# A change to a kernel

A Trainium2 kernel in raw Bass. Each change is traced through the code before it is run; then its result is given, and at the end why.

## The inputs

From the reference program:

~~~python
D_MODEL = 1024
BATCH = 1
SEQ = 256
DEPTH = 2
DEC_BATCH = 8
DEC_SEQ = 4
PAST_LEN = 2048
PAGE_SIZE = 128
N_AB_LAYERS = (DEPTH + 1) // 2
N_C_LAYERS = DEPTH // 2
H_A = 8
N_A = 64
C_A = H_A * N_A
W_LORA = 64
A_LORA = 64
G_LORA = 128
A_SHIFT_COLS = 3 * C_A + W_LORA + A_LORA + G_LORA
RWKV_GN_EPS = 64e-5
H_B = 4
DK_B = 128
DV_B = 128
C_B = H_B * DV_B
RET_CHUNK = 128
ROPE_THETA = 10000.0
RET_GN_EPS = 1e-5
AB_COLS = A_SHIFT_COLS + 2 * H_B * DK_B + 2 * C_B
H_C = 8
DK_C = 128
DV_C = 128
C_C = H_C * DV_C
CONV_W = 4
GDN_CHUNK = 64
N_QKV_C = 2 * H_C * DK_C + C_C
C_COLS = N_QKV_C + 2 * H_C + C_C
D_FF = 2816
LN_EPS = 1e-5
DEEPNORM_ALPHA = (2 * DEPTH) ** 0.25
DEEPNORM_BETA = (8 * DEPTH) ** -0.25
kernel_name = 'rwkv7_retnet_gdn_macaron_deepnorm_step'
~~~

The reference program's inputs, by name, type and shape:

~~~text
x_prompt: float32 [1, 256, 1024]
x_sample: float32 [8, 4, 1024]
state_rwkv_shift: float32 [1, 8, 1792]
state_rwkv: float32 [1, 8, 8, 64, 64]
state_ret: float32 [1, 8, 4, 128, 128]
state_gdn_conv: float32 [1, 8, 3, 3072]
state_gdn: float32 [1, 8, 8, 128, 128]
ln_g: float32 [2, 3, 1024]
ln_b: float32 [2, 3, 1024]
ffn_w_gate: float32 [2, 2, 1024, 2816]
ffn_w_up: float32 [2, 2, 1024, 2816]
ffn_w_down: float32 [2, 2, 2816, 1024]
ab_w_in: float32 [1, 1024, 3840]
ab_w_out: float32 [1, 1024, 1024]
rwkv_mu: float32 [1, 1792]
rwkv_w0: float32 [1, 512]
rwkv_w2: float32 [1, 64, 512]
rwkv_a0: float32 [1, 512]
rwkv_a2: float32 [1, 64, 512]
rwkv_g2: float32 [1, 128, 512]
rwkv_k_k: float32 [1, 512]
rwkv_k_a: float32 [1, 512]
rwkv_r_k: float32 [1, 8, 64]
rwkv_gn_g: float32 [1, 512]
rwkv_gn_b: float32 [1, 512]
ret_gn_g: float32 [1, 512]
ret_gn_b: float32 [1, 512]
gdn_w_in: float32 [1, 1024, 4112]
gdn_conv_w: float32 [1, 4, 3072]
gdn_A_log: float32 [1, 8]
gdn_dt_bias: float32 [1, 8]
gdn_norm_g: float32 [1, 128]
gdn_w_out: float32 [1, 1024, 1024]
~~~

## The kernel

This version passes the check below. Parts that the changes do not touch are left out, as marked.

~~~python
from contextlib import ExitStack
import numpy as np
import concourse.bass as bass
from concourse import mybir
F32 = mybir.dt.float32
F32R = mybir.dt.float32r
ALU = mybir.AluOpType
ACT = mybir.ActivationFunctionType
P = 128
D = 1024
DT = D // P
SEQ, DB, DS = 256, 8, 4
NS = DB * DS
T = SEQ + NS
F = 2816
FT = F // P
ALPHA = 4.0 ** 0.25
LN_EPS = 1e-5
RWKV_EPS = 64e-5
RET_EPS = 1e-5
# ... lines 21 to 33 left out
for _f, _m in ((0, None), (None, "ab"), (1, None), (2, None), (None, "gdn"), (3, None)):
    if _f is not None:
        STAGES += [(f"up{_f}", "up", 2 * FT), (f"down{_f}", "down", 2 * DT)]
    elif _m == "ab":
        STAGES += [("za", "za", ZA), ("zb", "zb", ZB), ("abo", "abo", DT)]
# ... lines 39 to 45 stand in the diff
def layout_constants():
    s = np.arange(P)[:, None]
    t = np.arange(P)[None, :]
# ... lines 49 to 52 left out
    allc["mean"] = np.full((P, P), 1.0 / D)
# ... lines 54 to 67 left out
    first = np.zeros(T, bool)
# ... lines 69 to 73 left out
    allc["eps"] = np.tile(np.array([LN_EPS, 4 * LN_EPS, RWKV_EPS, RET_EPS, 1e-6, 1.0])[None], (P, 1))
# ... lines 75 to 98 left out
    for group in (allc, ab, gd):
# ... lines 100 to 105 left out
        arrays.append(np.ascontiguousarray(np.concatenate(parts, 1)))
# ... lines 107 to 109 left out
PCOLS = {}
_at = 0
for _n, _w in (("ln_g", 48), ("ln_b", 48), ("mu", ZA), ("w0", 4), ("a0", 4), ("kk", 4), ("ka", 4), ("rk", 4),
               ("gng", 4), ("gnb", 4), ("rgg", 4), ("rgb", 4), ("conv", 4 * QKV), ("ng", 1), ("alog", 1),
               ("dtb", 1)):
# ... lines 115 to 126 stand in the diff
            for name in ("Y", "X" if l < LEVELS - 1 else "XT"):
                jobs.extend((name, tag, j, c, l) for j in range(2) for c in range(2))
    norm(0)
    jobs.extend((k, t) for k in ("lora_w", "lora_a", "gate") for t in range(4))
    jobs.extend(("l2", t) for t in range(4))
    jobs.extend(("bonus", t) for t in range(4))
    jobs.extend(("nat", j, m) for m in NAT_ORDER for j in range(3))
    jobs.extend(("gram", j, e, q) for j in range(2) for q in range(2) for e in range(2))
    jobs.extend(("MV", j, c) for j in range(2) for c in range(2))
# ... lines 136 to 138 left out
        jobs.extend((k, j, c) for k in ("OH", "QG") for c in range(2))
# ... lines 140 to 144 left out
    jobs.extend((k, t) for k in ("gnm", "gnv") for t in range(4))
# ... lines 146 to 179 left out
def bank_of(key):
    return JOBS[key] % JOB_BANKS
# ... lines 182 to 185 left out
    for name, kind, n in STAGES:
# ... lines 187 to 192 left out
TABLE, UNITS, _ = stage_table()
# ... lines 194 to 207 left out
PHASES = ["ffn0", "norm0", "ab0", "norm1", "ffn1", "norm2", "ffn2", "norm3", "gdn0", "norm4", "ffn3", "norm5"]
PHASE_STAGES = {ph: ([f"up{ph[3]}", f"down{ph[3]}"] if ph[:3] == "ffn" else []) for ph in PHASES}
PHASE_STAGES["ab0"] = ["za", "zb", "abo"]
# ... lines 211 to 216 stand in the diff
MIX_NAMES = {"blk", "id64", "rot", "cos", "sin", "rdec", "rdec4", "zeta", "zeta4", "xi", "xi4", "sel8"}
M_COLS = 25728
A_Z, A_KT, A_BATCH = 0, 0, 1152
# ... lines 220 to 228 left out
def delta_kernel(nc, a):
    ctx = ExitStack()
    with ctx:
        def sb(name, cols, dt=F32):
            return ctx.enter_context(nc.sbuf_tensor(name, [P] + list(cols), dt))
        _sems = {}
        def sem(name):
            if name not in _sems:
                _sems[name] = ctx.enter_context(nc.semaphore(name))
            return _sems[name]
        raw = [sb(f"raw{i}", [UW2]) for i in range(RAW)]
        whi = [sb(f"whi{i}", [UW2], F32R) for i in range(SPL)]
        wlo = [sb(f"wlo{i}", [UW2], F32R) for i in range(SPL)]
        x = sb("x", [DT, T])
        with ExitStack() as region:
            xhi_all = region.enter_context(nc.sbuf_tensor("xhi", [P, DT, TX], F32R))
            xlo_all = region.enter_context(nc.sbuf_tensor("xlo", [P, DT, TX], F32R))
# ... lines 246 to 251 stand in the diff
        cst = sb("cst", [CONST_ALL.shape[1]])
        mixc = sb("mixc", [3240])
        par = sb("par", [NPAR])
        with ExitStack() as region:
            hhi = region.enter_context(nc.sbuf_tensor("hhi", [P, FT, T], F32R))
            hlo = region.enter_context(nc.sbuf_tensor("hlo", [P, FT, T], F32R))
            sg = region.enter_context(nc.sbuf_tensor("sg", [P, 2, TX], F32))
            hb = region.enter_context(nc.sbuf_tensor("hb", [P, 2, T], F32))
            ub = region.enter_context(nc.sbuf_tensor("ub", [P, 2, TX], F32))
        M = ctx.enter_context(nc.sbuf_tensor("M", [P, M_COLS], F32))
        r3 = r[:].rearrange("p (d t) -> p d t", d=DT)
        kr = r[:].rearrange("p (t x s) -> p t x s", t=4, x=2)
        gemm = [ctx.enter_context(nc.psum_tensor(f"gemm{i}", [P, 512], F32)) for i in range(4)]
        jobb = [ctx.enter_context(nc.psum_tensor(f"job{i}", [P, 512], F32)) for i in range(JOB_BANKS)]
# ... lines 266 to 268 left out
        bank_free = [sem(f"bank_free{i}") for i in range(4)]
        filled = [sem(f"filled{i}") for i in range(JOB_BANKS)]
        drained = [sem(f"drained{i}") for i in range(JOB_BANKS)]
        x_hi, x_lo = sem("x_hi"), [sem("x_lo_even"), sem("x_lo_odd")]
        hid_hi, hid_lo = sem("hid_hi"), sem("hid_lo")
        def C(name, rows=slice(0, P)):
            at, w = CAT[name]
            src = mixc if name in MIX_NAMES else cst
            return src[rows, at:at + w]
        def pc(name, i=0, rows=slice(0, P)):
            at, _ = PCOLS[name]
            return par[rows, at + i:at + i + 1]
# ... lines 281 to 288 left out
        def full(key):
            return filled[bank_of(key)], uses_before(key) + 1
        def empty(key):
            return drained[bank_of(key)], uses_before(key)
        def out(key):
            return drained[bank_of(key)], uses_before(key) + 1
        def stage_read(eng, stage):
            kind, n, u0, use = TABLE[stage]
            for b in range(4):
                mine = sum(1 for k in range(n) if k % 4 == b and (kind != "down" or k % 2 == 0))
                if mine:
                    eng.wait_ge(bank_free[b], use[b] + mine)
# ... lines 301 to 303 left out
        def low_parts(eng, ops, version, first, src):
            for d in range(first, DT, 2):
                eng.wait_ge(x_hi, DT * version + d + 1)
                ops.tensor_tensor(xlo[:, d, :], src(d), xhi[:, d, :].bitcast(F32), ALU.subtract
                                  ).then_inc(x_lo[first], 1)
        def bc(ap, dim, n):
            v = ap.unsqueeze(dim)
            shape = list(v.shape)
            shape[dim] = n
            return v.to_broadcast(shape)
        def units(eng, n, body, peel=False, loop=True):
            loops = max((n - 2) // 4, 0) if loop else 0
            first = 1 if peel and loops else 0
# ... lines 317 to 371 left out
        def ab_tensor(pe, env):
            start, stage = env["start"], env["stage"]
            def fin(ins, key):
                ins.then_inc(filled[bank_of(key)], 1)
# ... lines 376 to 380 left out
            def behind(k):
                if k == 4:
                    pe.wait_ge(sem("const_in"), 64)
                    pe.wait_ge(sem("lora_act"), 1)
                    lora("lora_w", slice(0, 64), 12, 0)
                elif k == 5:
                    lora("lora_a", slice(64, P), 12, 0)
                elif k == 6:
                    pe.wait_ge(sem("lora_act"), 2)
                    lora("gate", slice(0, P), 13, 512)
                elif k == 7:
                    pe.wait_ge(sem("ksq"), 1)
                    for t in range(4):
                        bank = start(("l2", t))
                        fin(pe.matmul(bank[:, 0:T], C("blk"), a_tb[:, t, :], start=True, stop=True), ("l2", t))
# ... lines 396 to 726 left out
        def ab_scalar(act, env):
# ... lines 728 to 732 left out
            def rows_in(i, j, u0, use):
# ... lines 734 to 746 left out
                elif k in (4, 5, 6):
                    name, dst, bias = (("lora_w", a_ld, "w0"), ("lora_a", a_a, "a0"), ("gate", a_gate, None))[k - 4]
# ... lines 749 to 876 left out
        def ab_vector(dve, env):
# ... lines 878 to 1004 left out
            for e in range(2):
# ... lines 1006 to 1009 left out
                for xx in range(2):
                    ins = V.tensor_tensor(o[:, :, xx, :], src[:, :, xx, :], mask4("up4", 64, NROW), ALU.mult)
# ... lines 1012 to 1106 left out
            for h in range(4):
                ins = V.scalar_tensor_tensor(out=b_s[:, 1, h, :], in0=b_s[:, 0, h, :], scalar=GAMMA[h] ** P,
# ... lines 1109 to 1165 left out
        def ab_pool(pool, env):
# ... lines 1167 to 1234 left out
            for h in range(4):
                ins = G.tensor_tensor(b_vb[:, h, :, :], bc(b_vn[NROW, 2, h, :], 1, DB), bc(C("selb", NROW), 2, P),
# ... lines 1237 to 1300 left out
        def gdn_tensor(pe, env):
            start, stage = env["start"], env["stage"]
# ... lines 1303 to 1542 left out
        def gdn_scalar(act, env):
# ... lines 1544 to 1546 left out
            def done(ins, key):
# ... lines 1548 to 1561 left out
            def conv_in(k0, behind):
                def consume(i, j, u0, use):
                    k = i * 4 + (k0 + j)
                    act.wait_ge(unit_done, i * 4 + (u0 + j + 1))
                    nc.scalar.activation(g_raw[:, k, 3:3 + SEQ], gemm[j][:, 0:SEQ], ACT.Copy)
                    nc.scalar.activation(g_raw[:, k, 3 + SEQ:PADW].rearrange("p (b s) -> p b s", s=7)[:, :, 3:7],
                                         gemm[j][:, SEQ:T].rearrange("p (b s) -> p b s", s=DS), ACT.Copy
                                         ).then_inc(bank_free[j], 1)
                    if k0 or not isinstance(i, int) or i or j:
                        conv_out(i * 4 + (k0 + j - 1), (j - 1) % 2)
                    if behind and isinstance(i, int):
                        behind(4 * i + j)
# ... lines 1574 to 1613 left out
            def logs(n):
# ... lines 1615 to 1617 left out
                done(nc.scalar.activation(dst, jb(key, w).rearrange("p (h t) -> p h t", h=HC), ACT.Ln,
                                          bias=C("eps")[:, 4:5], scale=1.0 / P), key)
# ... lines 1620 to 1624 left out
            nc.scalar.activation(rows_e, rows_e, ACT.Ln, bias=C("eps", R32)[:, 5:6]).then_inc(sem("soft"), 1)
# ... lines 1626 to 1644 left out
            for l in range(1, LEVELS):
# ... lines 1646 to 1657 left out
                elif l == 4:
                    key = ("dsvk", 0)
                    act.wait_ge(*full(key))
                    for n, (dst, col) in enumerate(((q_xv, 0), (q_kd, 2))):
                        for g in range(2):
                            at = (2 * n + g) * P
                            ins = nc.scalar.activation(dst[:, g, :], jb(key)[:, at:at + P], ACT.Copy,
                                                       scale=q_tok[:, col, g:g + 1])
# ... lines 1666 to 1713 left out
        def gdn_vector(dve, env):
# ... lines 1715 to 1722 left out
            def conv(k0, behind):
                def consume(i, j, u0, use):
# ... lines 1725 to 1727 left out
                    for q in range(4):
# ... lines 1729 to 1732 left out
                        else:
                            dve.wait_ge(sem("conv"), k * 4 + q)
                            ins = V.scalar_tensor_tensor(out=g_acc[:, j % 2, :], in0=src, scalar=cw,
# ... lines 1736 to 1957 left out
        def gdn_pool(pool, env):
# ... lines 1959 to 2024 left out
            for h in range(4):
                G.tensor_tensor(g_s0[h], g_s0[h], bc(g_egc[:, h, 4:12], 2, P), ALU.mult).then_inc(sem("s0_scaled"), 1)
# ... lines 2027 to 2059 left out
        phases = PHASES
        @block.sync
        def _(sp):
# ... lines 2063 to 2079 left out
            for q in range(2):
                sp.wait_ge(sem("x_new"), DT * (n - len(LATE_SCALE)) + 4 * q + 4)
                sp.dma_start(a["y"][:, 4 * q:4 * q + 4, :], x[:, 4 * q:4 * q + 4, :]).then_inc(sem("y_stored"), 16)
            sp.wait_ge(sem("y_stored"), 32)
        def width(unit):
            return UW2 if FIRST_UNIT[unit][1] == "down" else UW1
# ... lines 2086 to 2095 left out
        def second_unit(n):
            u = TABLE[NORM_STAGE[n]][2] + TABLE[NORM_STAGE[n]][1] + 1
            return u if u < last_unit() else None
        def split_hi(act, i, c, w):
            act.wait_ge(raw_in[c % RAW], (i + (c // 4 + 1)) * 16)
            if c >= SPL:
                act.wait_ge(unit_done, i * 4 + (c - SPL + 1))
            nc.scalar.activation(whi[c % SPL][:, 0:w], raw[c % RAW][:, 0:w], ACT.Copy).then_inc(hi_ready, 1)
        def split_lo(dve, i, c, w):
            dve.wait_ge(hi_ready, i * 4 + (c + 1))
            nc.vector.tensor_tensor(wlo[c % SPL][:, 0:w], raw[c % RAW][:, 0:w],
                                    whi[c % SPL][:, 0:w].bitcast(F32), ALU.subtract).then_inc(lo_ready, 1)
        @block.tensor
        def _(pe):
            at = [0]
            def start(key):
                assert JOBS[key] == at[0], (key, at[0])
                at[0] += 1
                wait_count(pe, *empty(key))
                return jobb[bank_of(key)]
            def stage(name, version, behind=None, late=None):
# ... lines 2117 to 2123 stand in the diff
                    s = (u0 + j) % SPL
                    if kind == "down":
                        bank, parts, f0 = gemm[j - j % 2], 11, 11 * (j % 2)
                        hi, lo = hhi, hlo
                    else:
                        bank, parts, f0 = gemm[j], 8, 0
                        hi, lo = xhi_all, xlo_all
                    first_unit = isinstance(i, int) and i == 0 and j == 0
                    if first_unit and late is not None:
                        pe.wait_ge(sem("bias_hi"), k_)
                        pe.wait_ge(sem("bias_lo"), k_)
                    if kind == "down" and isinstance(i, int) and i == 0 and j < 2:
                        pe.wait_ge(hid_lo, FT * version + 11 * (j + 1))
                    if kind != "down" or j % 2 == 0:
                        wait_count(pe, bank_free[j], i + use[j])
                    for q in range(parts):
# ... lines 2140 to 2145 stand in the diff
                        pe.matmul(bank[:, 0:w_], wlo[s][:, w], hi[:, f0 + q, 0:w_], start=False, stop=False)
# ... lines 2147 to 2154 stand in the diff
                    mm.then_inc(unit_done, 1)
                    if behind:
                        behind(4 * i + j)
                units(pe, n, body, peel=True, loop=kind not in WRITTEN_OUT)
            def keep_warm(n, count=WARM):
                if f"norm{n}" == phases[-1]:
                    return
                names = [name for name, _, _ in STAGES]
                bank_use = TABLE[names[names.index(NORM_STAGE[n]) + 1]][3][0]
# ... lines 2164 to 2192 stand in the diff
                    ab_tensor(pe, env)
                elif kind == "gdn":
                    gdn_tensor(pe, env)
        @block.scalar
        def _(act):
            chain = [0]
            def link(ins):
                chain[0] += 1
                ins.then_inc(sem("act_chain"), 1)
                act.wait_ge(sem("act_chain"), chain[0])
            def stage(name, consume):
                kind, n, u0, use = TABLE[name]
                def body(i, j):
                    w = next_width(u0, kind, i, j)
                    if kind not in SPLIT_FIRST:
                        consume(i, j, u0, use)
                    if w and not left_to_norm(name, i, j):
                        split_hi(act, i, u0 + j + 2, w)
                    if kind in SPLIT_FIRST:
                        consume(i, j, u0, use)
                units(act, n, body, peel=u0 == 0 or kind in SPLIT_FIRST, loop=kind not in WRITTEN_OUT)
            def silu(i, j, u0, use):
                if j % 2 == 0:
                    act.wait_ge(unit_done, i * 4 + (u0 + j + 1))
                    if j == 0 or j == 2:
                        wait_count(act, bank_free[j + 1], i + use[j + 1])
                    nc.scalar.activation(sg[:, j // 2, 0:T], gemm[j][:, 0:T], ACT.Silu).then_inc(bank_free[j], 1)
            def late_stage(name, k):
                kind, n, u0, use = TABLE[name]
                def body(i, j):
# ... lines 2223 to 2229 stand in the diff
            def idle(i, j, u0, use):
# ... lines 2231 to 2265 stand in the diff
                    if f"norm{n}" != phases[-1]:
                        nc.scalar.activation(xhi[:, d, :], r3[:, d, :], ACT.Identity, bias=b).then_inc(x_hi, 1)
                    else:
                        nc.scalar.activation(x[:, d, :], r3[:, d, :], ACT.Identity, bias=b).then_inc(sem("x_new"), 1)
                if f"norm{n}" != phases[-1]:
                    for d in range(DT):
                        nc.scalar.activation(x[:, d, :], r3[:, d, :], ACT.Identity, bias=pc("ln_b", n * DT + d)
# ... lines 2273 to 2275 left out
            for q in range(2):
                split_hi(act, 0, q, UW1)
                act.wait_ge(sem(f"x_in{q}"), 16)
                for d in range(4 * q, 4 * q + 4):
                    nc.scalar.activation(xhi[:, d, :], x[:, d, :], ACT.Copy).then_inc(x_hi, 1)
            act.wait_ge(sem("scratch_set"), 1)
            env = dict(link=link, stage=stage, idle=idle)
            for ph in phases:
                kind, n = ph[:-1], int(ph[-1])
                if kind == "ffn":
                    preload(ACT.Silu)
                    if n == 0:
# ... lines 2288 to 2294 stand in the diff
                    ab_scalar(act, env)
                elif kind == "gdn":
                    gdn_scalar(act, env)
        @block.vector
        def _(dve):
            chain = [0]
            def link(ins):
                chain[0] += 1
                ins.then_inc(sem("dve_chain"), 1)
                dve.wait_ge(sem("dve_chain"), chain[0])
            def stage(name, consume):
                kind, n, u0, use = TABLE[name]
                def body(i, j):
                    w = next_width(u0, kind, i, j)
                    if kind not in SPLIT_FIRST:
                        consume(i, j, u0, use)
                    if w and not left_to_norm(name, i, j):
                        split_lo(dve, i, u0 + j + 2, w)
                    if kind in SPLIT_FIRST:
                        consume(i, j, u0, use)
                units(dve, n, body, peel=u0 == 0 or kind in SPLIT_FIRST, loop=kind not in WRITTEN_OUT)
            def gated(ffn):
                def consume(i, j, u0, use):
                    if j % 2 == 1:
                        h = j // 2
                        dve.wait_ge(unit_done, i * 4 + (u0 + j + 1))
                        dve.wait_ge(bank_free[j - 1], i + (use[j - 1] + 1))
                        wait_count(dve, hid_lo, i * 2 + FT * ffn)
                        nc.vector.tensor_tensor(hb[:, h, :], sg[:, h, 0:T], gemm[j][:, 0:T],
                                                ALU.mult).then_inc(bank_free[j], 1)
                return consume
# ... lines 2326 to 2349 stand in the diff
                            return
                        bank, d = j - 1, i * 2 + j // 2
                        if late is not None:
                            dve.wait_ge(sem("x_late"), d + (DT * late + 1))
                    else:
                        bank, d = j, i * 4 + j
                    dve.wait_ge(unit_done, i * 4 + (u0 + j + 1))
# ... lines 2357 to 2380 stand in the diff
                                                  ALU.subtract)
                    if d < DT - 1:
# ... lines 2383 to 2412 stand in the diff
                for d in (4 * q, 4 * q + 2):
                    dve.wait_ge(x_hi, d + 1)
                    nc.vector.tensor_tensor(xlo[:, d, :], x[:, d, :], xhi[:, d, :].bitcast(F32), ALU.subtract
                                            ).then_inc(x_lo[0], 1)
            env = dict(link=link, stage=stage, residual=residual)
            for ph in phases:
                kind, n = ph[:-1], int(ph[-1])
                if kind == "ffn":
                    if n == 0:
# ... lines 2422 to 2428 stand in the diff
                    ab_vector(dve, env)
                elif kind == "gdn":
                    gdn_vector(dve, env)
        @block.gpsimd
        def _(pool):
            nc.gpsimd.memset(act_scratch[:], 1.0).then_inc(sem("scratch_set"), 1)
            nc.gpsimd.memset(rstd[:], 1.0).then_inc(sem("scale_set"), 1)
            chain = [0]
            def link(ins):
                chain[0] += 1
                ins.then_inc(sem("pool_chain"), 1)
# ... lines 2440 to 2445 stand in the diff
                    if d == 0:
                        continue
                    ins = nc.gpsimd.tensor_tensor(xsum[:], r3[:, 0, :] if d == 1 else xsum[:], r3[:, d, :], ALU.add)
                    if d < DT - 2:
                        link(ins)
                ins.then_inc(sem("summed"), 1)
            def split_hidden(ffn):
                use = TABLE[f"up{ffn}"][3]
                def tile(i, h):
                    f = i * 2 + h
                    if ffn == 0:
                        pool.wait_ge(bank_free[2 * h + 1], i + (use[2 * h + 1] + 1))
# ... lines 2458 to 2461 left out
                    nc.gpsimd.tensor_tensor(hlo[:, f, :], hb[:, h, :], hhi[:, f, :].bitcast(F32),
                                            ALU.subtract).then_inc(hid_lo, 1)
                with pool.Fori(0, FT // 2) as i:
                    tile(i, 0)
                    tile(i, 1)
            def late_x(ffn):
# ... lines 2468 to 2473 stand in the diff
            low_parts(pool, nc.gpsimd, 0, 1, lambda d: x[:, d, :])
            pool.dma_start(cst[:], a["const"]).then_inc(sem("const_in"), 16)
            pool.dma_start(mixc[:, 0:CONST_AB.shape[1]], a["const_ab"]).then_inc(sem("const_in"), 16)
            pool.dma_start(par[:], a["par"]).then_inc(sem("const_in"), 16)
            pool.dma_start(g2w2, a["lora"]).then_inc(sem("const_in"), 16)
            for ph in phases:
# ... lines 2480 to 2505 left out
def lay_out(i):
# ... lines 2507 to 2510 left out
    for name, kind, n in STAGES:
# ... lines 2512 to 2539 left out
    par = np.zeros((P, NPAR), f)
# ... lines 2541 to 2543 left out
    put("ln_g", _tiles(i["ln_g"].reshape(-1)))
    put("ln_b", _tiles(i["ln_b"].reshape(-1)))
    for name, key in (("mu", "rwkv_mu"), ("w0", "rwkv_w0"), ("a0", "rwkv_a0"), ("kk", "rwkv_k_k"), ("ka", "rwkv_k_a"),
                      ("rk", "rwkv_r_k"), ("gng", "rwkv_gn_g"), ("gnb", "rwkv_gn_b"), ("rgg", "ret_gn_g"),
                      ("rgb", "ret_gn_b")):
# ... lines 2549 to 2590 left out
~~~

## The check

Each version is built for the chip and then run in the instruction-level simulator with its race detector on. The run must end, and the outputs must be finite and agree with the reference within bounds. A version can fail by a data race, a semaphore race, a deadlock, NaN or inf, wrong values, a read of memory that it has not written, or a refusal by the build. The simulator fills memory that was never written with NaN and refuses most reads of bytes that still belong to an earlier tile.

## Change 1, to the kernel above

~~~diff
--- before.py
+++ after.py
@@ -39,7 +39,7 @@
     else:
         STAGES += [("ba", "ba", 1), ("qk", "conv", 16), ("v", "conv", 8), ("zg", "gate", 8), ("gdo", "out", DT)]
 SPLIT_FIRST = ("conv", "gate", "za", "zb")
-WRITTEN_OUT = ("za", "zb", "abo")
+WRITTEN_OUT = ("za", "zb", "abo", "down")
 WARM = 16
 ZA_ORDER = [12, 13, 4, 5, 6, 7, 0, 1, 2, 3, 8, 9, 10, 11]
 ZPW = 1 + SEQ + DB * 5
@@ -115,12 +115,14 @@
     PCOLS[_n] = (_at, _w)
     _at += _w
 NPAR = _at
-LN_B = PCOLS["ln_b"][0]
+LN_B, LN_G = PCOLS["ln_b"][0], PCOLS["ln_g"][0]
 JOB_BANKS = 4
 NAT_ORDER = (0, 3, 1, 2)
 def plan_jobs():
     jobs = []
     def norm(n):
+        if n in (0, 2, 3, 5):
+            jobs.append(("first", n))
         jobs.extend([("mean", n), ("var", n)])
     def invert(tag):
         for l in range(1, LEVELS):
@@ -211,6 +213,9 @@
 PHASE_STAGES["gdn0"] = ["ba", "qk", "v", "zg", "gdo"]
 NORM_STAGE = {0: "down0", 1: "abo", 2: "down1", 3: "down2", 4: "gdo", 5: "down3"}
 LATE_SCALE = {1: 1, 2: 2, 4: 3}
+LATE_OF = {f: n for n, f in LATE_SCALE.items()}
+EARLY = {0: 0, 2: 1, 3: 2, 5: 3}
+BOTH = 2
 TX = T + 2
 X_VERSION = {0: 1, 1: 3, 2: 4, 3: 5, 4: 7}
 FFN_VERSION = {0: 0, 1: 3, 2: 4, 3: 7}
@@ -246,6 +251,8 @@
         xhi, xlo = xhi_all[:, :, 0:T], xlo_all[:, :, 0:T]
         s0_space = sb("s0_space", [2 * DT * TX])
         rstd = sb("rstd", [TX])
+        first_mean = sb("first_mean", [T])
+        rest_mean = sb("rest_mean", [T])
         xsum = sb("xsum", [T])
         act_scratch = sb("act_scratch", [2])
         r = sb("r", [DT * T])
@@ -2117,7 +2124,8 @@
                 kind, n, u0, use = TABLE[name]
                 w_ = T if late is None else TX
                 if late is not None:
-                    var_bank = start(("var", late))
+                    if late != BOTH:
+                        var_bank = start(("var", late))
                     k_ = sorted(LATE_SCALE).index(late) + 1
                 def body(i, j):
                     pe.wait_ge(lo_ready, i * 4 + (u0 + j + 1))
@@ -2140,6 +2148,8 @@
                         w = slice(q * P, (q + 1) * P)
                         first = q == 0 and f0 == 0
                         last = q == parts - 1 and (kind != "down" or j % 2 == 1)
+                        if first_unit and late == BOTH and q == DT - 1:
+                            rest(late)
                         if first_unit and kind != "down":
                             pe.wait_ge(x_hi, DT * version + q + 1)
                         pe.matmul(bank[:, 0:w_], whi[s][:, w], hi[:, f0 + q, 0:w_], start=first, stop=False)
@@ -2147,8 +2157,10 @@
                         if first_unit and kind != "down":
                             pe.wait_ge(x_lo[q % 2], DT // 2 * version + q // 2 + 1)
                         mm = pe.matmul(bank[:, 0:w_], whi[s][:, w], lo[:, f0 + q, 0:w_], start=False, stop=last)
-                        if first_unit and late is not None:
-                            pe.wait_ge(sem("squared"), DT * late + q + 1)
+                        if first_unit and late == BOTH and q == DT - 1:
+                            spread(late)
+                        if first_unit and late is not None and late != BOTH:
+                            pe.wait_ge(sem("squared"), DT * (late // 4) + q + 1)
                             sq = pe.matmul(var_bank[:, 0:T], C("mean"), x[:, q, :], start=q == 0, stop=q == DT - 1)
                             if q == DT - 1:
                                 sq.then_inc(filled[bank_of(("var", late))], 1)
@@ -2164,29 +2176,54 @@
                 wait_count(pe, bank_free[0], bank_use)
                 for _ in range(count):
                     pe.matmul(gemm[0][:, 0:T], C("mean"), xsum[:], start=True, stop=True)
+            def first_tiles(n):
+                def behind(u):
+                    if u == 4:
+                        if n == 0:
+                            pe.wait_ge(sem("const_in"), 64)
+                        use = TABLE[NORM_STAGE[n]][3]
+                        bank = start(("first", n))
+                        for d in range(2):
+                            pe.wait_ge(bank_free[2 * d], use[2 * d] + 1)
+                        pe.matmul(bank[:, 0:T], C("mean"), r3[:, 0, :], start=True, stop=False)
+                        pe.matmul(bank[:, 0:T], C("mean"), r3[:, 1, :], start=False, stop=True
+                                  ).then_inc(filled[bank_of(("first", n))], 1)
+                return behind
+            def rest(n):
+                bank = start(("mean", n))
+                pe.wait_ge(sem("summed"), n + 1)
+                pe.matmul(bank[:, 0:T], C("mean"), xsum[:], start=True, stop=False)
+                pe.wait_ge(sem("early"), DT * EARLY[n] + DT)
+                pe.matmul(bank[:, 0:T], C("mean"), r3[:, DT - 1, :], start=False, stop=True
+                          ).then_inc(filled[bank_of(("mean", n))], 1)
+            def spread(n):
+                bank = start(("var", n))
+                pe.wait_ge(sem("squares_summed"), (DT - 2) * (EARLY[n] + 1))
+                pe.matmul(bank[:, 0:T], C("mean"), x[:, 0, :], start=True, stop=False)
+                pe.wait_ge(sem("early_sq"), DT * EARLY[n] + DT)
+                pe.matmul(bank[:, 0:T], C("mean"), x[:, DT - 1, :], start=False, stop=True
+                          ).then_inc(filled[bank_of(("var", n))], 1)
             def norm(n):
-                pe.wait_ge(sem("const_in"), 64)
+                if n == BOTH:
+                    return
+                if n in EARLY:
+                    rest(n)
+                    spread(n)
+                    keep_warm(n, 13)
+                    return
                 bank = start(("mean", n))
                 pe.wait_ge(sem("summed"), n + 1)
                 pe.matmul(bank[:, 0:T], C("mean"), xsum[:], start=True, stop=False)
                 stage_read(pe, NORM_STAGE[n])
                 pe.matmul(bank[:, 0:T], C("mean"), r3[:, DT - 1, :], start=False, stop=True
                           ).then_inc(filled[bank_of(("mean", n))], 1)
-                if n in LATE_SCALE:
-                    keep_warm(n, 4)
-                    return
-                bank = start(("var", n))
-                for d in range(DT):
-                    pe.wait_ge(sem("squared"), DT * n + d + 1)
-                    mm = pe.matmul(bank[:, 0:T], C("mean"), x[:, d, :], start=(d == 0), stop=(d == DT - 1))
-                mm.then_inc(filled[bank_of(("var", n))], 1)
-                keep_warm(n)
+                keep_warm(n, 4)
             env = dict(start=start, stage=stage)
             for ph in phases:
                 kind, n = ph[:-1], int(ph[-1])
                 if kind == "ffn":
                     stage(f"up{n}", FFN_VERSION[n], late={v: k for k, v in LATE_SCALE.items()}.get(n))
-                    stage(f"down{n}", n)
+                    stage(f"down{n}", n, first_tiles({v: k for k, v in EARLY.items()}[n]))
                 elif kind == "norm":
                     norm(n)
                 elif kind == "ab":
@@ -2223,7 +2260,10 @@
                     if not isinstance(i, int) or i or j:
                         split_hi(act, i, u0 + j + 2, next_width(u0, kind, i, j))
                     if j % 2 == 0:
-                        act.wait_ge(bank_free[j], i + (use[j] + 1))
+                        if LATE_OF[k + 1] == BOTH:
+                            act.wait_ge(sem("gate_moved"), i * 2 + (j // 2 + 1))
+                        else:
+                            act.wait_ge(bank_free[j], i + (use[j] + 1))
                         o = sg[:, j // 2, 0:T]
                         nc.scalar.activation(o, o, ACT.Silu, bias=sg[:, j // 2, T:T + 1]).then_inc(sem("gate_on"), 1)
                 units(act, n, body, peel=True)
@@ -2231,35 +2271,84 @@
                 pass
             def preload(func):
                 nc.scalar.activation(act_scratch[:, 0:1], act_scratch[:, 1:2], func)
+            def operand_edges(n):
+                nc.scalar.activation(xhi_all[:, :, T:T + 1], par[:, LN_B + DT * n:LN_B + DT * n + DT].unsqueeze(2), ACT.Copy)
+                nc.scalar.activation(xhi_all[:, :, T + 1:TX], par[:, LN_G + DT * n:LN_G + DT * n + DT].unsqueeze(2), ACT.Copy,
+                                     scale=-1.0).then_inc(sem("bias_hi"), 1)
+            def tile_parts(n, d):
+                act.wait_ge(sem("early"), DT * EARLY[n] + d + 1)
+                if n == BOTH:
+                    nc.scalar.activation(xhi[:, d, :], r3[:, d, :], ACT.Copy, scale=pc("ln_g", n * DT + d)
+                                         ).then_inc(x_hi, 1)
+                if d < DT - 1 or n != BOTH:
+                    tile_square(n, d)
+            def tile_square(n, d):
+                nc.scalar.activation(x[:, d, :], r3[:, d, :], ACT.Square).then_inc(sem("early_sq"), 1)
+            def early_tiles(n):
+                def consume(i, j, u0, use):
+                    u = 4 * i + j
+                    if u == 1 and n == BOTH:
+                        operand_edges(n)
+                    elif u == 5:
+                        if n == 0:
+                            act.wait_ge(sem("const_in"), 64)
+                        key = ("first", n)
+                        act.wait_ge(*full(key))
+                        nc.scalar.activation(first_mean[:], jobb[bank_of(key)][:, 0:T], ACT.Copy, scale=4.0
+                                             ).then_inc(drained[bank_of(key)], 1)
+                    elif u == 7:
+                        for d in range(3):
+                            tile_parts(n, d)
+                    elif u > 7 and u % 2 == 1:
+                        tile_parts(n, (u - 3) // 2)
+                return consume
+            def rest_parts(n):
+                key = ("mean", n)
+                act.wait_ge(*full(key))
+                src = jobb[bank_of(key)][:, 0:T]
+                nc.scalar.activation(rest_mean[:], src, ACT.Copy).then_inc(sem("rest"), 1)
+                nc.scalar.activation(first_mean[:], src, ACT.Square).then_inc(drained[bank_of(key)], 1)
+            def root(n):
+                act.wait_ge(*out(("var", n)))
+                eps = C("eps")[:, 1:2]
+                nc.scalar.activation(rstd[:, 0:T], rstd[:, 0:T], ACT.Sqrt, bias=eps).then_inc(sem("root"), 1)
             def norm(n):
-                if n == 0:
-                    act.wait_ge(sem("const_in"), 64)
                 preload(ACT.Sqrt)
-                late = n in LATE_SCALE
-                if late:
+                if n == BOTH:
+                    tile_parts(n, DT - 1)
                     split_hi(act, 0, second_unit(n), width(second_unit(n)))
-                    nc.scalar.activation(xhi_all[:, :, T:TX], bc(par[:, LN_B + DT * n:LN_B + DT * n + DT], 2, 2), ACT.Copy
-                                         ).then_inc(sem("bias_hi"), 1)
+                    tile_square(n, DT - 1)
+                    rest_parts(n)
+                    u = second_unit(n) + 1
+                    split_hi(act, 0, u, width(u))
+                    root(n)
+                    return
+                if n in EARLY:
+                    tile_parts(n, DT - 1)
+                    rest_parts(n)
+                    root(n)
+                    if second_unit(n):
+                        split_hi(act, 0, second_unit(n), width(second_unit(n)))
+                    finish_norm(n)
+                    return
+                split_hi(act, 0, second_unit(n), width(second_unit(n)))
+                nc.scalar.activation(xhi_all[:, :, T:TX], bc(par[:, LN_B + DT * n:LN_B + DT * n + DT], 2, 2), ACT.Copy
+                                     ).then_inc(sem("bias_hi"), 1)
                 for d in range(DT):
                     if d < DT - 1:
-                        act.wait_ge(sem("centred"), (DT - 1) * n + d + 1)
+                        act.wait_ge(sem("centred"), (DT - 1) * (n // 2 - n // 4) + d + 1)
                     else:
                         act.wait_ge(*out(("mean", n)))
-                    if late:
-                        nc.scalar.activation(xhi[:, d, :], r3[:, d, :], ACT.Copy, scale=pc("ln_g", n * DT + d)
-                                             ).then_inc(x_hi, 1)
+                    nc.scalar.activation(xhi[:, d, :], r3[:, d, :], ACT.Copy, scale=pc("ln_g", n * DT + d)
+                                         ).then_inc(x_hi, 1)
                     nc.scalar.activation(x[:, d, :], r3[:, d, :], ACT.Square).then_inc(sem("squared"), 1)
-                if second_unit(n) and not late:
-                    split_hi(act, 0, second_unit(n), width(second_unit(n)))
-                if late:
-                    u = second_unit(n) + 1
-                    split_hi(act, 0, u, width(u))
+                u = second_unit(n) + 1
+                split_hi(act, 0, u, width(u))
                 act.wait_ge(*full(("var", n)))
-                eps = C("eps")[:, (0 if n in (1, 4) else 1):][:, 0:1]
+                eps = C("eps")[:, 0:1]
                 nc.scalar.activation(rstd[:, 0:T], jobb[bank_of(("var", n))][:, 0:T], ACT.Sqrt,
                                      bias=eps).then_inc(drained[bank_of(("var", n))], 1)
-                if late:
-                    return
+            def finish_norm(n):
                 for d in range(DT):
                     act.wait_ge(sem("scaled"), DT * (n - sum(k < n for k in LATE_SCALE)) + d + 1)
                     b = pc("ln_b", n * DT + d)
@@ -2288,7 +2377,7 @@
                         stage("up0", silu)
                     else:
                         late_stage(f"up{n}", n - 1)
-                    stage(f"down{n}", idle)
+                    stage(f"down{n}", early_tiles({v: k for k, v in EARLY.items()}[n]))
                 elif kind == "norm":
                     norm(n)
                 elif kind == "ab":
@@ -2326,24 +2415,48 @@
             def late_stage(name, k):
                 kind, n, u0, use = TABLE[name]
                 V = nc.vector
+                both = LATE_OF[k + 1] == BOTH
                 def body(i, j):
                     h = j // 2
                     dve.wait_ge(unit_done, i * 4 + (u0 + j + 1))
                     if j % 2 == 0:
                         wait_count(dve, sem("hidden"), i * 2 + (FT * k + h - 1))
                         V.tensor_tensor(sg[:, h, :], gemm[j][:, 0:TX], rstd[:], ALU.mult).then_inc(bank_free[j], 1)
+                        if both:
+                            dve.wait_ge(bank_free[j], i + (use[j] + 1))
+                            V.scalar_tensor_tensor(out=sg[:, h, 0:T], in0=rest_mean[:], scalar=sg[:, h, T + 1:TX],
+                                                   in1=sg[:, h, 0:T], op0=ALU.mult, op1=ALU.add
+                                                   ).then_inc(sem("gate_moved"), 1)
                     else:
                         V.tensor_tensor(ub[:, h, :], gemm[j][:, 0:TX], rstd[:], ALU.mult).then_inc(bank_free[j], 1)
+                        if both:
+                            dve.wait_ge(bank_free[j], i + (use[j] + 1))
+                            V.scalar_tensor_tensor(out=ub[:, h, 0:T], in0=rest_mean[:], scalar=ub[:, h, T + 1:TX],
+                                                   in1=ub[:, h, 0:T], op0=ALU.mult, op1=ALU.add
+                                                   ).then_inc(sem("up_moved"), 1)
                     if not isinstance(i, int) or i or j:
                         split_lo(dve, i, u0 + j + 2, next_width(u0, kind, i, j))
                     if j % 2 == 1:
-                        dve.wait_ge(bank_free[j], i + (use[j] + 1))
+                        if both:
+                            dve.wait_ge(sem("up_moved"), i * 2 + (h + 1))
+                        else:
+                            dve.wait_ge(bank_free[j], i + (use[j] + 1))
                         dve.wait_ge(sem("gate_on"), i * 2 + (FT * k + h + 1))
                         wait_count(dve, hid_lo, i * 2 + (FT * (k + 1) + h - 1))
                         V.scalar_tensor_tensor(out=hb[:, h, :], in0=ub[:, h, 0:T], scalar=ub[:, h, T:T + 1],
                                                in1=sg[:, h, 0:T], op0=ALU.add, op1=ALU.mult).then_inc(sem("hidden"), 1)
                 units(dve, n, body, peel=True)
-            def residual(scale, kind, late=None):
+            def centre(n, d, use):
+                if d == 2:
+                    dve.wait_ge(*out(("first", n)))
+                for t in ((0, 1, 2) if d == 2 else (d,)):
+                    dve.wait_ge(bank_free[2 * (t % 2)], use[2 * (t % 2)] + t // 2 + 1)
+                    nc.vector.tensor_tensor(r3[:, t, :], r3[:, t, :], first_mean[:], ALU.subtract
+                                            ).then_inc(sem("early"), 1)
+                if n == BOTH and d > 2:
+                    for t in ((0, 1, 2) if d == 3 else (d - 1,)):
+                        unscaled_low(n, t)
+            def residual(scale, kind, late=None, early=None):
                 def consume(i, j, u0, use):
                     if kind == "down":
                         if j % 2 == 0:
@@ -2357,24 +2470,82 @@
                     nc.vector.scalar_tensor_tensor(out=r3[:, d, :], in0=x[:, d, :], scalar=scale,
                                                    in1=gemm[bank][:, 0:T], op0=ALU.mult,
                                                    op1=ALU.add).then_inc(bank_free[bank], 1)
+                    if kind == "down" and d >= 2:
+                        centre(early, d, use)
                 return consume
             def unscaled_low(n, d):
                 dve.wait_ge(x_hi, DT * X_VERSION[n] + d + 1)
                 nc.vector.scalar_tensor_tensor(out=xlo[:, d, :], in0=r3[:, d, :], scalar=pc("ln_g", n * DT + d),
                                                in1=xhi[:, d, :].bitcast(F32), op0=ALU.mult, op1=ALU.subtract
                                                ).then_inc(x_lo[d % 2], 1)
+            def deviation(n):
+                dve.wait_ge(*full(("var", n)))
+                dve.wait_ge(*out(("mean", n)))
+                nc.vector.tensor_tensor(rstd[:, 0:T], jobb[bank_of(("var", n))][:, 0:T], first_mean[:], ALU.subtract
+                                        ).then_inc(drained[bank_of(("var", n))], 1)
+            def inverse(n):
+                dve.wait_ge(sem("root"), EARLY[n] + 1)
+                link(nc.vector.reciprocal(rstd[:, 0:T], rstd[:, 0:T]))
+            def low_edges(n):
+                k_ = sorted(LATE_SCALE).index(n) + 1
+                dve.wait_ge(sem("bias_hi"), k_)
+                if n == BOTH:
+                    nc.vector.tensor_tensor(xlo_all[:, :, T:T + 1], par[:, LN_B + DT * n:LN_B + DT * n + DT].unsqueeze(2),
+                                            xhi_all[:, :, T:T + 1].bitcast(F32), ALU.subtract)
+                    nc.vector.scalar_tensor_tensor(out=xlo_all[:, :, T + 1:TX],
+                                                   in0=par[:, LN_G + DT * n:LN_G + DT * n + DT].unsqueeze(2), scalar=-1.0,
+                                                   in1=xhi_all[:, :, T + 1:TX].bitcast(F32), op0=ALU.mult,
+                                                   op1=ALU.subtract).then_inc(sem("bias_lo"), 1)
+                else:
+                    nc.vector.tensor_tensor(xlo_all[:, :, T:TX], bc(par[:, LN_B + DT * n:LN_B + DT * n + DT], 2, 2),
+                                            xhi_all[:, :, T:TX].bitcast(F32), ALU.subtract).then_inc(sem("bias_lo"), 1)
             def norm(n, stage_name):
                 if n == 0:
                     dve.wait_ge(sem("scale_set"), 1)
-                    dve.wait_ge(sem("const_in"), 64)
                 stage_read(dve, stage_name)
-                late = n in LATE_SCALE
-                if late:
+                if n == BOTH:
+                    unscaled_low(n, DT - 1)
                     split_lo(dve, 0, second_unit(n), width(second_unit(n)))
-                    k_ = sorted(LATE_SCALE).index(n) + 1
-                    dve.wait_ge(sem("bias_hi"), k_)
-                    nc.vector.tensor_tensor(xlo_all[:, :, T:TX], bc(par[:, LN_B + DT * n:LN_B + DT * n + DT], 2, 2),
-                                            xhi_all[:, :, T:TX].bitcast(F32), ALU.subtract).then_inc(sem("bias_lo"), 1)
+                    low_edges(n)
+                    deviation(n)
+                    u = second_unit(n) + 1
+                    split_lo(dve, 0, u, width(u))
+                    inverse(n)
+                    nc.vector.tensor_tensor(rest_mean[:], rest_mean[:], rstd[:, 0:T], ALU.mult).then_inc(sem("moved"), 1)
+                    dve.wait_ge(sem("moved"), 1)
+                    return
+                if n in EARLY:
+                    k_ = EARLY[n]
+                    dve.wait_ge(sem("rest"), k_ + 1)
+                    def take_rest(d):
+                        nc.vector.tensor_tensor(r3[:, d, :], r3[:, d, :], rest_mean[:], ALU.subtract
+                                                ).then_inc(sem("even"), 1)
+                    take_rest(0)
+                    deviation(n)
+                    take_rest(1)
+                    take_rest(2)
+                    if second_unit(n):
+                        split_lo(dve, 0, second_unit(n), width(second_unit(n)))
+                    inverse(n)
+                    done = sum(k < n for k in (0, 3, 5))
+                    for d in range(DT):
+                        if d < 3:
+                            dve.wait_ge(sem("even"), 3 * done + d + 1)
+                        else:
+                            dve.wait_ge(sem("rest_taken"), 5 * done + d - 2)
+                        nc.vector.scalar_tensor_tensor(out=r3[:, d, :], in0=r3[:, d, :], scalar=pc("ln_g", n * DT + d),
+                                                       in1=rstd[:, 0:T], op0=ALU.mult, op1=ALU.mult
+                                                       ).then_inc(sem("scaled"), 1)
+                    if f"norm{n}" != phases[-1]:
+                        for d in range(DT):
+                            dve.wait_ge(x_hi, DT * X_VERSION[n] + d + 1)
+                            nc.vector.scalar_tensor_tensor(out=xlo[:, d, :], in0=r3[:, d, :],
+                                                           scalar=pc("ln_b", n * DT + d),
+                                                           in1=xhi[:, d, :].bitcast(F32), op0=ALU.add,
+                                                           op1=ALU.subtract).then_inc(x_lo[d % 2], 1)
+                    return
+                split_lo(dve, 0, second_unit(n), width(second_unit(n)))
+                low_edges(n)
                 dve.wait_ge(*full(("mean", n)))
                 for d in range(DT):
                     ins = nc.vector.tensor_tensor(r3[:, d, :], r3[:, d, :], jobb[bank_of(("mean", n))][:, 0:T],
@@ -2383,30 +2554,13 @@
                         ins.then_inc(sem("centred"), 1)
                     else:
                         ins.then_inc(drained[bank_of(("mean", n))], 1)
-                    if late and d > 0:
+                    if d > 0:
                         unscaled_low(n, d - 1)
-                if late:
-                    unscaled_low(n, DT - 1)
-                    u = second_unit(n) + 1
-                    split_lo(dve, 0, u, width(u))
-                    dve.wait_ge(*out(("var", n)))
-                    link(nc.vector.reciprocal(rstd[:, 0:T], rstd[:, 0:T]))
-                    return
-                if second_unit(n):
-                    split_lo(dve, 0, second_unit(n), width(second_unit(n)))
+                unscaled_low(n, DT - 1)
+                u = second_unit(n) + 1
+                split_lo(dve, 0, u, width(u))
                 dve.wait_ge(*out(("var", n)))
                 link(nc.vector.reciprocal(rstd[:, 0:T], rstd[:, 0:T]))
-                for d in range(DT):
-                    nc.vector.scalar_tensor_tensor(out=r3[:, d, :], in0=r3[:, d, :], scalar=pc("ln_g", n * DT + d),
-                                                   in1=rstd[:, 0:T], op0=ALU.mult, op1=ALU.mult
-                                                   ).then_inc(sem("scaled"), 1)
-                if f"norm{n}" != phases[-1]:
-                    for d in range(DT):
-                        dve.wait_ge(x_hi, DT * X_VERSION[n] + d + 1)
-                        nc.vector.scalar_tensor_tensor(out=xlo[:, d, :], in0=r3[:, d, :],
-                                                       scalar=pc("ln_b", n * DT + d),
-                                                       in1=xhi[:, d, :].bitcast(F32), op0=ALU.add,
-                                                       op1=ALU.subtract).then_inc(x_lo[d % 2], 1)
             for q in range(2):
                 split_lo(dve, 0, q, UW1)
                 dve.wait_ge(sem(f"x_in{q}"), 16)
@@ -2422,7 +2576,8 @@
                         stage("up0", gated(n))
                     else:
                         late_stage(f"up{n}", n - 1)
-                    stage(f"down{n}", residual(2.0 * ALPHA, "down", n - 1 if n else None))
+                    stage(f"down{n}", residual(2.0 * ALPHA, "down", n - 1 if n else None,
+                                                 {v: k for k, v in EARLY.items()}[n]))
                 elif kind == "norm":
                     norm(n, NORM_STAGE[n])
                 elif kind == "ab":
@@ -2440,6 +2595,28 @@
                 pool.wait_ge(sem("pool_chain"), chain[0])
             def sum_tiles(n):
                 kind, _, _, use = TABLE[NORM_STAGE[n]]
+                if n in EARLY:
+                    k_ = DT * EARLY[n]
+                    for d in range(1, DT - 1):
+                        pool.wait_ge(sem("early"), k_ + d + 1)
+                        ins = nc.gpsimd.tensor_tensor(xsum[:], r3[:, 0, :] if d == 1 else xsum[:], r3[:, d, :], ALU.add)
+                        if d < DT - 2:
+                            link(ins)
+                        else:
+                            ins.then_inc(sem("summed"), 1)
+                        pool.wait_ge(sem("early_sq"), k_ + d + 1)
+                        if d > 1:
+                            pool.wait_ge(sem("squares_summed"), (DT - 2) * EARLY[n] + d - 1)
+                        nc.gpsimd.tensor_tensor(x[:, 0, :], x[:, 0, :], x[:, d, :], ALU.add
+                                                ).then_inc(sem("squares_summed"), 1)
+                    if n != BOTH:
+                        pool.wait_ge(sem("rest"), EARLY[n] + 1)
+                        for d in range(3, DT):
+                            if d == DT - 1:
+                                pool.wait_ge(sem("early"), k_ + DT)
+                            nc.gpsimd.tensor_tensor(r3[:, d, :], r3[:, d, :], rest_mean[:], ALU.subtract
+                                                    ).then_inc(sem("rest_taken"), 1)
+                    return
                 for d in range(DT - 1):
                     bank = 2 * (d % 2) if kind == "down" else d % 4
                     pool.wait_ge(bank_free[bank], use[bank] + (d // 2 if kind == "down" else d // 4) + 1)
@@ -2468,6 +2645,8 @@
                 n = {v: k for k, v in LATE_SCALE.items()}[ffn]
                 for d in range(DT):
                     link(nc.gpsimd.tensor_tensor(x[:, d, :], r3[:, d, :], rstd[:, 0:T], ALU.mult))
+                    if n == BOTH:
+                        link(nc.gpsimd.tensor_tensor(x[:, d, :], x[:, d, :], rest_mean[:], ALU.subtract))
                     nc.gpsimd.tensor_scalar(x[:, d, :], x[:, d, :], pc("ln_g", n * DT + d), pc("ln_b", n * DT + d),
                                             ALU.mult, ALU.add).then_inc(sem("x_late"), 1)
             env = dict(link=link)
~~~

### Trace

1. Hunks in order.
- `WRITTEN_OUT` gains "down".
- `LN_G` is added. `plan_jobs` gets `("first", n)` for n in 0, 2, 3, 5, so later job banks shift.
- `LATE_OF`, `EARLY` and `BOTH = 2` are added.
- SBUF gains `first_mean` and `rest_mean`, 288 fp32 each.
- Tensor: `rest`/`spread` sit inside up2's first unit, `first_tiles` sits behind down unit 4, and `norm` is reduced.
- Scalar: `early_tiles`, `operand_edges`, `rest_parts`, `root`, `finish_norm`; new counts for `centred`.
- Vector: `centre`, `deviation`, `inverse`, `low_edges`, and the mean correction in `late_stage`.
- Pool: `sum_tiles` sums squares and removes the mean. `late_x` subtracts `rest_mean`.

2. Down stages now have integer i. With `loop=False`, `loops` is 0 for all three engines that pass the same expression. Down has 16 units, so u runs 0 to 15. On Vector, `d = i * 2 + j // 2` is an integer 0 to 7, as `if kind == "down" and d >= 2` needs.

3. Do the job starts keep the plan's order? For n=0 they are first (down0), mean, var. For n=1, mean starts in norm and var in up1. For n=2, first starts in down1; `norm` returns at once; in up2 at q=7 `rest` starts mean and `spread` starts var. The `if late != BOTH` guard stops a second var start. Each job drains once: first and mean by Scalar, var by Vector in `deviation` (norms 1 and 4 as before). Banks inside a mixer phase rotate uniformly and are reached through `bank_of` where printed.

4. Can down deadlock around u=4 to 7?
- Tensor's behind(4) needs `bank_free[0]` at use+1 (d=0, Vector u=1) and `bank_free[2]` at use+1 (d=1, u=3). Neither depends on unit 5.
- Scalar u=5 waits full(first), copies with scale 4, and drains.
- Vector u=5 waits unit 5, does d=2, then out(first). Unit 5's low part was split at Vector u=3, so unit 5 can run.
- At u=7 Vector raises `early` to 4, then `unscaled_low` 0 to 2 wait on `x_hi`. Scalar u=7 sends these in `tile_parts` 0 to 2, needing only `early` 3 from u=5.
- Middle trip, u=9: Vector needs `x_hi` of tile 3, and Scalar runs `tile_parts((9-3)//2 = 3)` with `early` 4. At u=15 it is tile 6 with `early` 7 from u=13. Tile 7 is in norm. No cycle.

5. Counts.
- `early`: d=2 gives 3 and d=3..7 give 5, so 8 per norm; base `DT * EARLY[n]` fits.
- `early_sq`: 8, for BOTH 7 plus `tile_square(n, 7)`.
- `squares_summed`: d=1..6 gives 6 = DT-2.
- `even` is 3 and `rest_taken` 5 for norms 0, 3, 5; `done` is 0, 1, 2.
- `squared` is now raised only by norms 1 and 4: `late // 4` gives 0 and 1. `centred`: n//2 - n//4 is 0 for 1 and 1 for 4. `root` and `rest` go up once per EARLY index.
- `summed` is one per norm, and up2 waits for 3.

6. Does up2's first unit hang? Tensor waits for `bias_hi` 2 (raised at down1 u=1) and `bias_lo` 2. Vector's norm does `unscaled_low(7)`, `split_lo` of unit u0+1, then `low_edges`, none of which needs up2. At q=7 `rest` needs summed and early, and `spread` needs all squares. Scalar squares tile 7 before it waits for mean. Scalar splits u0+2 after `rest_parts`, and Vector reaches `deviation` before its own split of u0+2. `root` waits out(var), which Vector gave before `inverse`. Every wait has an earlier source.

7. `operand_edges` overwrites columns T and T+1 of `xhi_all` while down1 runs. Might up1 still be reading them? `whi[c % SPL]` is indexed without i inside four-unit loops, so SPL must divide 4; its value is left out. If it is 2, the split at u=0 waits unit_done u0+1 and all of up1 is finished. If it is 4, that split waits only u0-1, and the last up1 unit would be open. The byte count leans to 2: with RAW 4 and SPL 4, whi/wlo alone would be 8 × 5632 bytes, beside M's 102912, r and x 18432, `s0_space` 18560, mixc 12960 and raw 22528. That is 220448 bytes, above the roughly 208 KiB usable. SPL 2 leaves room, so the edge write is ordered. The tile writes at u=7 come later still.

8. Same-engine reads after writes. `centre` waits `bank_free` for tile t before reading r3. `unscaled_low` waits x_hi, which follows `early`. `scaled` operations wait `even`/`rest_taken`. `inverse` is linked before `rest_mean * rstd`, and `moved` is waited for. In `late_stage`, `bank_free[j]` precedes the in-place correction; `up_moved` and `gate_moved` precede the next readers. Pool waits `squares_summed` between its in-place adds, and xsum is linked.

9. Overwrites across engines. Centring tiles 0 and 1 follows Tensor's first matmuls through out(first). Square into `first_mean` follows full(mean), which needs all eight `early`. Pool's subtraction waits `rest`, behind the squares on Scalar's FIFO and behind the mean matmul. `finish_norm` writes x after scaled, root and full(var), so the x[:,0] and x[:,7] reads have ended.

10. `late_x` for BOTH reads the rewritten `rest_mean` and has no wait of its own; its caller is left out. It needed order for rstd and x before as well. If it follows `split_hidden`, `hidden` comes after Vector's wait on `moved`. A bare wait on the reciprocal's chain would leave a race, but the printed lines show none.

11. The constant wait removed from Vector's norm: par arrives there through out(first), since Scalar and Tensor both wait const_in 64 for n=0 first.

12. Arithmetic. Two tiles times 1/1024 times 4 is their mean. Variance is mean square minus rest squared, plus eps index 1, the 4e-5 used before. In up2 column T is W·b, column T+1 is -W·g, and rstd there stays 1.0 from the memset. So the correction is rest·rstd·(-W·g), as required, and `late_x` subtracts the same product before gain and bias.

13. Operands. The edges are [P,8,1] against [P,8,1]; the correction scalar is [P,1] fp32 in SBUF; Pool touches no PSUM. Vector reads one PSUM input in `deviation`. Growth is 2304 bytes; with SPL 2 the printed items stay several KiB below the limit, but cst's width is left out.

14. Weighing. Nothing printed fails. The riskiest new access is Pool's read of `rest_mean` in `late_x`, closed by `dve.wait_ge(sem("moved"), 1)` standing ahead of every `hidden`, provided the unseen caller follows that semaphore. Next come the edge write at u=1 and the space. The forecast is a pass, with a data race as the main alternative.

Verdict before the run: it passes the check (chance of passing: 77 in 100).

### Result

The version passed the check. It also gave the right result on a Trainium2 chip.

## Why change 1 passed

A near version deadlocked:

~~~text
DeadlockException: Deadlock detected!
simulate(): machine quiescent with 47 timeline(s) still parked — deadlock:
  core 0 I-10668: parked on SemWait { wait: SyncWait { sync_type: semaphore, id: 106, ant_name: Some("unit_done"), wait_mode: sem_ge_imm, wait_value: Some(260), wait_reg: None }, receive_overhead_ns: 8 }
  core 0 I-13002: parked on SemWait { wait: SyncWait { sync_type: semaphore, id: 104, ant_name: Some("hi_ready"), wait_mode: sem_ge_imm, wait_value: Some(262), wait_reg: None }, receive_overhead_ns: 7 }
[cut]
~~~

From that version to this one:

~~~diff
--- before.py
+++ after.py
@@ -2161,5 +2161,5 @@
                             spread(late)
                         if first_unit and late is not None and late != BOTH:
-                            pe.wait_ge(sem("squared"), DT * (late // 2) + q + 1)
+                            pe.wait_ge(sem("squared"), DT * (late // 4) + q + 1)
                             sq = pe.matmul(var_bank[:, 0:T], C("mean"), x[:, q, :], start=q == 0, stop=q == DT - 1)
                             if q == DT - 1:
~~~

The variance of norm 4 is where this could most easily break. `squared` is now raised only by the Scalar loop that norms 1 and 4 reach, because the `n in EARLY` and `n == BOTH` paths return first. That loop gives 8 increments each, 16 in all. Tensor's wait in the late up stage is `pe.wait_ge(sem("squared"), DT * (late // 4) + q + 1)`. It asks for 1 to 8 when `late` is 1 and 9 to 16 when `late` is 4, which is exactly what is raised.

The near version differs only in `DT * (late // 2) + q + 1`. For `late` 1 it is the same, but for `late` 4 it asks for 17 to 24. The count stops at 16, so Tensor parks in up3's first unit at q = 0, before that unit's `mm.then_inc(unit_done, 1)`. The printed message shows waits on `unit_done` (260) and `hi_ready` (262). They are likely the engines starved behind it; the part that would show the `squared` wait is cut.

The rule comes from the code: a `wait_ge` needs increments that add up to at least the number it names.

The trace in hindsight. Step 5 decided it: `late // 4` gives 0 and 1 against two norms of 8 increments, which recounts to 16 raised and 16 asked. Steps 3, 4 and 6 close other new waits, and their counts hold. Step 14 is false in "standing ahead of every `hidden`": up1 raises 22 `hidden` before the `moved` wait, which precedes only the increments from up2 on. Step 7 rested on a guess for SPL and RAW, step 10 on the unseen caller of `late_x`, and step 13 on that SPL and the unprinted width of `cst`. The pass settles that the build has the space. It also shows that the simulator's race detector found nothing at the edge write or in `late_x`; the right result on the chip is one outcome, not a proof of order there.

To carry over. When a change removes some producers of a counted semaphore, list the remaining callers, sum their increments, and evaluate each wait's index formula for every caller, the last one included, so that no wait asks for more than is raised.
